# A change to a kernel

A Trainium2 kernel in Tile. Each change is traced through the code before it is run; then its result is given, and at the end why.

## The reference

~~~python
import math
import jax, jax.numpy as jnp
from jax import lax
import numpy as np
D_MODEL = 1024
BATCH = 1
SEQ = 512
DEPTH = 1
HEAD_DIM = 64
N_HEADS_FOX = 8
N_HEADS_DSA = 8
N_IDX_HEADS = 8
IDX_DIM = 64
TOPK_MAX = 256
Q_BLOCK = 128
N_BUCKETS = 32
MAX_DISTANCE = 128
D_FF = 2816
EPS = 1e-6
NEG_INF = -1e30
FOX_W = N_HEADS_FOX * HEAD_DIM
DSA_W = N_HEADS_DSA * HEAD_DIM
IDX_Q_W = N_IDX_HEADS * IDX_DIM
IN_SPLITS = (FOX_W, FOX_W, FOX_W, N_HEADS_FOX,
             DSA_W, HEAD_DIM, HEAD_DIM,
             IDX_Q_W, IDX_DIM, N_IDX_HEADS,
             D_MODEL, D_MODEL)
IN_WIDTH = 3 * FOX_W + N_HEADS_FOX + DSA_W + 2 * HEAD_DIM + IDX_Q_W + IDX_DIM + N_IDX_HEADS + 2 * D_MODEL
kernel_name = "hybrid_fox_dsa_macaron_gated"
def rms_norm(x, g):
    xf = x.astype(jnp.float32)
    y = xf * lax.rsqrt(jnp.mean(xf * xf, axis=-1, keepdims=True) + EPS)
    return (y * g.astype(jnp.float32)).astype(x.dtype)
def swiglu_ffn(x, g, w_gate, w_up, w_down):
    h = rms_norm(x, g)
    return (jax.nn.silu(h @ w_gate) * (h @ w_up)) @ w_down
def t5_causal_bucket(rel):
    max_exact = N_BUCKETS // 2
    relf = jnp.maximum(rel, 1).astype(jnp.float32)
    large = max_exact + (jnp.log(relf / max_exact) / math.log(MAX_DISTANCE / max_exact)
                         * (N_BUCKETS - max_exact)).astype(jnp.int32)
    large = jnp.minimum(large, N_BUCKETS - 1)
    return jnp.where(rel < max_exact, rel, large)
def split_columns(z):
    outs, off = [], 0
    for w in IN_SPLITS:
        outs.append(z[..., off:off + w])
        off += w
    return outs
def fox_attention(q, k, v, log_f):
    S = q.shape[1]
    cum = jnp.cumsum(log_f, axis=1).transpose(0, 2, 1)
    scale = HEAD_DIM ** -0.5
    outs = []
    for start in range(0, S, Q_BLOCK):
        end = start + Q_BLOCK
        logits = jnp.einsum('bqhd,bkhd->bhqk', q[:, start:end], k[:, :end]).astype(jnp.float32) * scale
        logits = logits + cum[:, :, start:end, None] - cum[:, :, None, :end]
        qpos = jnp.arange(start, end)[:, None]
        kpos = jnp.arange(end)[None, :]
        logits = jnp.where(kpos <= qpos, logits, NEG_INF)
        p = jax.nn.softmax(logits, axis=-1).astype(v.dtype)
        outs.append(jnp.einsum('bhqk,bkhd->bqhd', p, v[:, :end]))
    return jnp.concatenate(outs, axis=1)
def dsa_attention(q, k, v, q_idx, k_idx, w_idx, rel_bias):
    S = q.shape[1]
    topk = min(TOPK_MAX, S // 4)
    scale = HEAD_DIM ** -0.5
    idx_scale = IDX_DIM ** -0.5
    w = w_idx.astype(jnp.float32) * (N_IDX_HEADS ** -0.5)
    gather = jax.vmap(lambda arr, ind: arr[ind])
    outs = []
    for start in range(0, S, Q_BLOCK):
        end = start + Q_BLOCK
        n_keys = min(S, max(end, topk))
        qpos = jnp.arange(start, end)
        kpos = jnp.arange(n_keys)
        causal = kpos[None, :] <= qpos[:, None]
        s_idx = jax.nn.relu(jnp.einsum('bqhd,bkd->bqhk', q_idx[:, start:end],
                                       k_idx[:, :n_keys]).astype(jnp.float32) * idx_scale)
        score = jnp.einsum('bqhk,bqh->bqk', s_idx, w[:, start:end])
        score = jnp.where(causal[None], score, NEG_INF)
        _, sel = lax.top_k(score, topk)
        valid = sel <= qpos[None, :, None]
        k_sel = gather(k, sel)
        v_sel = gather(v, sel)
        logits = jnp.einsum('bqhd,bqkd->bhqk', q[:, start:end], k_sel).astype(jnp.float32) * scale
        bucket = t5_causal_bucket(jnp.maximum(qpos[None, :, None] - sel, 0))
        bias = rel_bias.astype(jnp.float32)[bucket]
        logits = logits + bias.transpose(0, 3, 1, 2)
        logits = jnp.where(valid[:, None], logits, NEG_INF)
        p = jax.nn.softmax(logits, axis=-1).astype(v.dtype)
        outs.append(jnp.einsum('bhqk,bqkd->bqhd', p, v_sel))
    return jnp.concatenate(outs, axis=1)
def setup_inputs(seed: int = 0) -> dict:
    key = jax.random.key(seed)
    ks = jax.random.split(key, 24)
    f32 = jnp.float32
    def dense(k, fan_in, fan_out):
        return jax.random.normal(k, (fan_in, fan_out), f32) * fan_in ** -0.5
    def gain(k, n):
        return 1.0 + 0.02 * jax.random.normal(k, (n,), f32)
    return {
        "x": jax.random.normal(ks[0], (BATCH, SEQ, D_MODEL), f32),
        "ffn1_norm": gain(ks[1], D_MODEL),
        "ffn1_w_gate": dense(ks[2], D_MODEL, D_FF),
        "ffn1_w_up": dense(ks[3], D_MODEL, D_FF),
        "ffn1_w_down": dense(ks[4], D_FF, D_MODEL),
        "mix_norm": gain(ks[5], D_MODEL),
        "w_in": dense(ks[6], D_MODEL, IN_WIDTH),
        "b_forget": 1.0 + 0.1 * jax.random.normal(ks[7], (N_HEADS_FOX,), f32),
        "fox_q_norm": gain(ks[8], HEAD_DIM),
        "fox_k_norm": gain(ks[9], HEAD_DIM),
        "dsa_q_norm": gain(ks[10], HEAD_DIM),
        "dsa_k_norm": gain(ks[11], HEAD_DIM),
        "rel_bias": 0.5 * jax.random.normal(ks[12], (N_BUCKETS, N_HEADS_DSA), f32),
        "w_branch_a": dense(ks[13], FOX_W, D_MODEL),
        "w_branch_b": dense(ks[14], DSA_W, D_MODEL),
        "w_out": dense(ks[15], D_MODEL, D_MODEL),
        "ffn2_norm": gain(ks[16], D_MODEL),
        "ffn2_w_gate": dense(ks[17], D_MODEL, D_FF),
        "ffn2_w_up": dense(ks[18], D_MODEL, D_FF),
        "ffn2_w_down": dense(ks[19], D_FF, D_MODEL),
    }
def reference(x, ffn1_norm, ffn1_w_gate, ffn1_w_up, ffn1_w_down, mix_norm, w_in, b_forget,
              fox_q_norm, fox_k_norm, dsa_q_norm, dsa_k_norm, rel_bias,
              w_branch_a, w_branch_b, w_out, ffn2_norm, ffn2_w_gate, ffn2_w_up, ffn2_w_down):
    B, S, _ = x.shape
    for _layer in range(DEPTH):
        x = x + 0.5 * swiglu_ffn(x, ffn1_norm, ffn1_w_gate, ffn1_w_up, ffn1_w_down)
        h = rms_norm(x, mix_norm)
        (fq, fk, fv, ff, dq, dk, dv, iq, ik, iw, ga, gb) = split_columns(h @ w_in)
        fq = rms_norm(fq.reshape(B, S, N_HEADS_FOX, HEAD_DIM), fox_q_norm)
        fk = rms_norm(fk.reshape(B, S, N_HEADS_FOX, HEAD_DIM), fox_k_norm)
        fv = fv.reshape(B, S, N_HEADS_FOX, HEAD_DIM)
        log_f = jax.nn.log_sigmoid((ff + b_forget).astype(jnp.float32))
        o_a = fox_attention(fq, fk, fv, log_f).reshape(B, S, FOX_W)
        dq = rms_norm(dq.reshape(B, S, N_HEADS_DSA, HEAD_DIM), dsa_q_norm)
        dk = rms_norm(dk, dsa_k_norm)
        iq = iq.reshape(B, S, N_IDX_HEADS, IDX_DIM)
        o_b = dsa_attention(dq, dk, dv, iq, ik, iw, rel_bias).reshape(B, S, DSA_W)
        merged = jax.nn.sigmoid(ga) * (o_a @ w_branch_a) + jax.nn.sigmoid(gb) * (o_b @ w_branch_b)
        x = x + merged @ w_out
        x = x + 0.5 * swiglu_ffn(x, ffn2_norm, ffn2_w_gate, ffn2_w_up, ffn2_w_down)
    return x
_drawn_inputs = setup_inputs
def setup_inputs(seed=0):
    import zlib
    import numpy as np
    out = dict(_drawn_inputs(seed))
    spreads = {}
    factors = {'ffn1_norm': 4.753,
     'mix_norm': 4.041,
     'b_forget': 4.808,
     'fox_q_norm': 8.0,
     'fox_k_norm': 8.0,
     'dsa_q_norm': 8.0,
     'dsa_k_norm': 8.0,
     'ffn2_norm': 7.522,
     'rel_bias': 3.072}
    for name, (base, spread) in spreads.items():
        noise = np.random.default_rng([zlib.crc32(name.encode()), seed]).standard_normal(out[name].shape)
        drawn = base * np.exp(spread * noise) if base else spread * noise
        out[name] = __import__('jax').numpy.asarray(drawn.astype(out[name].dtype))
    for name, factor in factors.items():
        out[name] = (out[name] * factor).astype(out[name].dtype)
    return out
~~~

## The kernel

This version passes the check below. Parts that the changes do not touch are left out, as marked.

~~~python
from contextlib import ExitStack, nullcontext
from itertools import chain, cycle
import numpy as np
import concourse.bass as bass
import concourse.tile as tile
from concourse import mybir
from concourse.masks import make_identity
from concourse._compat import with_exitstack
F32 = mybir.dt.float32
F32R = mybir.dt.float32r
AF = mybir.ActivationFunctionType
OP = mybir.AluOpType
AX = mybir.AxisListType
PSUM = bass.MemoryType.PSUM
P = 128
T = 512
NT = T // P
D = 1024
KD = D // P
DFF = 2816
KF = DFF // P
FILL = (2.1, 2.3, 2.0, 2.0, 1.7, 1.7, 1.7, 1.7, 2.0, 2.0, 1.4, 1.5, 1.2, 1.2, 1.9, 2.3)
FILL_LAST = 0.8
FILL_IX = 0.5
TOPK_PRE, TOPK_BEAT = 1.3, 1
W_COLS, W_AT = 1088, 8
EARLY_GATES = 4
MM = 0.64
WARM = 7
H = 8
DH = 64
TOPK = 128
EPS = 1e-6
# ... lines 34 to 41 stand in the diff
def tile_hybrid_layer(ctx: ExitStack, tc: tile.TileContext, a: dict):
    nc = tc.nc
    V, S, G, PE = nc.vector, nc.scalar, nc.gpsimd, nc.tensor
    ctx.enter_context(tc.manual_schedule(engines={mybir.EngineType.PE}))
    const = ctx.enter_context(tc.tile_pool(name="const", bufs=1))
    xpool = ctx.enter_context(tc.tile_pool(name="xpool", bufs=1))
    wpool = ctx.enter_context(tc.tile_pool(name="wpool", bufs=3))
    tmp = ctx.enter_context(tc.tile_pool(name="tmp", bufs=6))
    small = ctx.enter_context(tc.tile_pool(name="small", bufs=4))
    psum = ctx.enter_context(tc.tile_pool(name="psum", bufs=1, space=PSUM))
    acc_tags = [cycle(("acc0", "acc1", "acc2"))]
    def acc_tile(name, tag=None):
        return psum.tile([P, T], F32, tag=tag or next(acc_tags[0]), name=name)
    def tmp_tile(name):
        return tmp.tile([P, T], F32, tag="t", name=name)
    ones = const.tile([P, P], F32, name="ones")
    G.memset(ones, 1.0)
    idle = psum.tile([P, T], F32, tag="pt", bufs=2, name="idle")
    for _ in range(WARM):
# ... lines 61 to 64 left out
    G.memset(trin, 1.0)
    G.affine_select(out=trin, in_=trin, compare_op=OP.is_ge, fill=0.0, base=0,
                    pattern=[[1, P]], channel_multiplier=-1)
    cpos = const.tile([P, P], F32, name="cpos")
    G.memset(cpos, 0.0)
    G.affine_select(out=cpos, in_=cpos, compare_op=OP.is_ge, fill=BIG, base=0,
                    pattern=[[-1, P]], channel_multiplier=1)
    nhalf = const.tile([P, 8], F32, name="nhalf")
    G.memset(nhalf, -0.5)
    gains = const.tile([P, 3, KD], F32, name="gains")
    x = [const.tile([P, T], F32, name=f"x{d}") for d in range(KD)]
    hg = const.tile([P, 4], F32, name="hg")
    bf = const.tile([P, H], F32, name="bf")
    xh, xl = [None] * KD, [None] * KD
# ... lines 79 to 94 stand in the diff
        if raw is None:
            raw = raw_tile(next(raw_tags))
        wh, wl = (wpool.tile([P, W_COLS], F32R, tag=nm, name=nm)[:, at:at + 1024] for nm in ("wh", "wl"))
        with tc.high_priority(offset=1 if first else 30):
            nc.sync.dma_start(raw[:, :f].rearrange("p (n m) -> p n m", n=n), src)
            S.copy(wh[:, :f], raw[:, :f])
            if by_dma:
                S.mul(wl[:, :f], wh[:, :f].bitcast(F32), -1.0)
                added.append(G.dma_start(wl[:, :f].rearrange("p (n m) -> p n m", n=n), src, accum_op=OP.add))
            else:
                lo_eng[0].tensor_sub(wl[:, :f], raw[:, :f], wh[:, :f].bitcast(F32))
        return (wh[:, :f].rearrange("p (n m) -> p n m", n=n),
                wl[:, :f].rearrange("p (n m) -> p n m", n=n))
# ... lines 108 to 111 left out
    def prep(d, gi):
        g = gains[:, gi, d:d + 1]
        if d % 2 == 0:
            for i, (part, nm) in enumerate(((xh, "xh"), (xl, "xl"))):
                t = stream(HK * i + d // 2, F32R, nm)
                part[d], part[d + 1] = t[:, :T], t[:, T:]
        if first and d == 0:
            V.tensor_scalar(xh[d], x[d], g, None, op0=OP.mult)
        else:
            S.mul(xh[d], x[d], g)
        yield
        V.scalar_tensor_tensor(xl[d], x[d], g, xh[d].bitcast(F32), op0=OP.mult, op1=OP.subtract)
    def square(d):
        sq = tmp.tile([P, T], F32, tag="ssq", bufs=1, name="ssq") if d == 0 else tmp_tile("sq")
# ... lines 126 to 133 left out
    def norm_stats():
        ps = psum.tile([P, T], F32, tag="pt", bufs=2, name="ps_ssq")
# ... lines 136 to 138 left out
        V.tensor_scalar(v, ps[:, 0:NT], 1.0 / D, EPS, op0=OP.mult, op1=OP.add)
        r = small.tile([P, NT], F32, tag="rstd", bufs=2, name="rstd")
        G.tensor_tensor(r, v, nhalf[:, 0:NT], op=OP.pow)
        yield r
        pb = psum.tile([P, T], F32, tag="pt", bufs=2, name="ps_rb")
        for t in range(NT):
            PE.transpose(pb[:, t * P:(t + 1) * P], r[:, t:t + 1].to_broadcast([P, P]), ident)
        rb = tmp.tile([P, T], F32, tag="rb", bufs=1, name="rb")
        V.tensor_copy(rb, pb)
        yield rb
    def split_to(parts, src, behind=None):
        h, l = parts
        S.copy(h, src)
        with tc.issue_after(behind.ins) if behind else nullcontext():
            V.tensor_sub(l, src, h.bitcast(F32))
    def fm_product(w, name, midway={}, ps=None):
        ps = acc_tile(name) if ps is None else ps
        for k in range(KD):
            mm3(ps, w[0][:, k], w[1][:, k], xh[k], xl[k], k == 0, k == KD - 1)
            if k in midway:
                midway[k]()
        return ps
    def merge_in(d, ps, neg, lows, parts):
        k, g = d % HK, gains[:, 2, d:d + 1]
        lo, hi = slice(0, HT), slice(HT, T)
        cast = done = None
        def behind(ins):
            return tc.issue_after(ins.ins) if ins else nullcontext()
        def scaled(h, l, cols):
            with behind(cast):
                S.mul(h, x[d][:, cols], g)
            with behind(done):
                V.scalar_tensor_tensor(l, x[d][:, cols], g, h.bitcast(F32), op0=OP.mult, op1=OP.subtract)
        if d < HK:
            V.tensor_add(x[d], ps, x[d])
            xn, ta = tmp_tile("xn"), tmp_tile("ta")
            S.mul(xn[:, hi], x[d][:, hi], g)
            scaled(*parts["b1"], lo)
            V.scalar_tensor_tensor(ta[:, lo], x[d][:, lo], g, xn[:, hi], op0=OP.mult, op1=OP.subtract)
            lows[k] = xn, ta
            add_square(d)
            return None
        (xn, ta), tb = lows[k], tmp_tile("tb")
        V.tensor_add(x[d][:, hi], ps[:, hi], x[d][:, hi])
        first = V.scalar_tensor_tensor(tb[:, lo], x[d][:, hi], neg, ta[:, lo], op0=OP.mult, op1=OP.subtract)
        with behind(first):
            V.tensor_add(x[d][:, lo], ps[:, lo], x[d][:, lo])
        h, l = parts["tb"]
        cast = S.copy(h[:, lo], tb[:, lo])
        V.scalar_tensor_tensor(ta[:, hi], x[d][:, hi], g, xn[:, hi], op0=OP.mult, op1=OP.subtract)
        done = V.tensor_sub(l[:, lo], tb[:, lo], h[:, lo].bitcast(F32))
        with behind(done):
            V.scalar_tensor_tensor(tb[:, hi], x[d][:, lo], neg, tb[:, lo], op0=OP.mult, op1=OP.subtract)
        split_to(parts["ta"], ta, done)
        split_to([z[:, hi] for z in parts["tb"]], tb[:, hi], done)
        scaled(*parts["b2"], slice(0, T))
        with behind(cast):
            sq = square(d)
        with behind(done):
# ... lines 198 to 221 stand in the diff
                              if j < 3 else [stream(6 + i, F32R, "ax") for i in range(2)])
                return [t[:, f % 2 * T:f % 2 * T + T] for t in act[q]]
            def split_act(f, u, late):
                h, l = act_tiles(f)
                S.copy(h, u)
                if late:
                    S.mul(l, h.bitcast(F32), -1.0)
                    G.dma_start(l, u, accum_op=OP.add)
                else:
                    V.tensor_sub(l, u, h.bitcast(F32))
            def activate(f, pg, pu, rb):
                g = tmp_tile("g")
                V.tensor_mul(g, pg, rb)
                S.activation(g, g, AF.Silu)
# ... lines 236 to 280 stand in the diff
                def run(w):
# ... lines 282 to 294 stand in the diff
                def view(ps):
                    return ps.rearrange("p (m t) -> p m t", m=2)
                def product(bank, w, b, start):
                    wh, wl = (z.rearrange("p (m k c) -> p m k c", m=2, k=HK) for z in w)
                    for m in range(2):
                        for k in range(HK):
# ... lines 301 to 308 stand in the diff
                def gu_tile():
                    return stream(2 + next(gu_at), F32, "gu").rearrange("p (m t) -> p m t", m=2)
                def split_a():
                    t["s1"] = stream(0, F32, "s1")
                    V.tensor_add(t["s1"], raw["c"][0], raw["d"][0])
                    return split_w(raw["a"][0])
                def split_s2():
# ... lines 316 to 335 stand in the diff
                    t["c1"] = tmp_tile("c1")
                    S.copy(t["c1"], t["A"])
# ... lines 338 to 344 stand in the diff
                def run_s1(w):
                    t["C"] = acc_tile("pC")
# ... lines 347 to 356 stand in the diff
                    V.scalar_tensor_tensor(t["gu2"][:, :, HT:], view(t["C"]), -1.0, view(u3), op0=OP.mult, op1=OP.subtract)
                def run_b(w):
                    product(t["A"], w, moving("b2", 0), False)
                    S.copy(t["gu1"][:, :, :HT], view(t["A"]))
                def run_d(w):
                    product(t["B"], w, moving("tb", 1), False)
                    V.scalar_tensor_tensor(t["gu2"][:, :, :HT], view(t["B"]), -1.0, view(t["c1"]), op0=OP.mult, op1=OP.subtract)
                    finish(2 * q + 1, t["gu2"])
                def run_s4(w):
                    product(t["C"], w, moving("b2", 1), False)
                    V.tensor_add(t["gu1"][:, :, HT:], view(t["C"]), view(t["u2"]))
                    finish(2 * q, t["gu1"])
                load = {z: (z, 0, wp[q - plains // 2, i]) for i, z in enumerate("abcd")}
                return [Step(raw, [load["c"], load["d"], load["a"]], split_a, run_a),
# ... lines 371 to 388 stand in the diff
                    else:
                        V.scalar_tensor_tensor(x[d][:, cols], ps, 0.5, x[d][:, cols], op0=OP.mult, op1=OP.add)
# ... lines 391 to 403 stand in the diff
                        ps = acc_tile("pd")[:, cols]
                        products(w, ps, order, cols)
                        update(d, ps, cols)
# ... lines 407 to 416 stand in the diff
                steps += [plain(wd[d][:, lo:hi], hi - lo, run_down(d, lo, hi, open_downs)) for d in range(KD)]
                steps[1 - KD].ahead = 2
            if first:
                pg[0], pu = acc_tile("pg"), acc_tile("pu")
                for ks in ((0, 1), (2, 3), (4, 5), (6, 7)):
                    for k in ks:
                        for ps, w in zip((pg[0], pu), first):
                            PE.matmul(ps, w[k][0], xh[k], start=k == 0, stop=False)
                        for ps, w in zip((pg[0], pu), first):
                            PE.matmul(ps, w[k][1], xh[k], start=False, stop=False)
                    for k in ks:
                        for ps, w in zip((pg[0], pu), first):
# ... lines 429 to 435 stand in the diff
                free.remove(tag)
                used.append(tag)
                t = ap.tile([P, 1024], F32, tag=tag, name=tag) if tag in ("rd", "re") else raw_tile(tag)
                steps[i].raw[key] = t, tag
                nc.sync.dma_start(t[:, :f * P].rearrange("p (n m) -> p n m", n=f) if f else t, src)
            def look_ahead(i, ahead=None):
                for j in range(i, min(i + (ahead or steps[i].ahead), len(steps))):
                    if j not in ws:
                        while queue and queue[0][0] <= j:
                            load()
                        ws[j] = steps[j].split()
                        free.update(steps[j].raw[z][1] for z in steps[j].frees)
                while not ahead and queue and queue[0][0] <= i + 6 and free:
                    load()
            if first:
                first.clear()
                with tc.manual_schedule(engines={mybir.EngineType.SP, mybir.EngineType.Activation,
                                                 mybir.EngineType.DVE}):
                    for j, ds in ((1, range(1, 5)), (2, range(5, KD))):
                        look_ahead(0, j)
                        for d in ds:
                            hold[0] = add_square(d)
                    V.tensor_scalar(gq, hg[:, 0:2], -0.125, None, op0=OP.mult)
            for i, st in enumerate(steps):
# ... lines 460 to 471 stand in the diff
        raws = {}
        def fetch(src, lo, hi, eng=nc.sync):
            raws[src, lo] = raw = bp.tile([P, 1024], F32, name=f"{src}{lo}")[:, :(hi - lo) * P]
            eng.dma_start(raw.rearrange("p (n m) -> p n m", m=P), a[src][0][:, lo:hi])
        def fetch_x(d, eng=nc.sync):
            eng.dma_start(x[d], a["x"][:, d, :])
        def split_both(lo):
            for src in ("w_gate1", "w_up1"):
                parts = [bp.tile(list(raws[src, lo].shape), F32R, name=f"{src}{lo}{i}") for i in "hl"]
                S.copy(parts[0], raws[src, lo])
                raws[src, lo] = raws[src, lo], parts
            yield
            for dst, src in zip(first, ("w_gate1", "w_up1")):
                raw, (wh, wl) = raws[src, lo]
                V.tensor_sub(wl, raw, wh.bitcast(F32))
                dst += [(wh[:, at:at + P], wl[:, at:at + P]) for at in range(0, wh.shape[1], P)]
# ... lines 488 to 491 left out
        nc.sync.dma_start(gains, a["gains"])
        fetch_x(1)
        for src in ("w_gate1", "w_up1"):
            fetch(src, 2, 4)
        for d in (2, 3):
            fetch_x(d)
        for src in ("w_gate1", "w_up1"):
            fetch(src, 4, 8)
        for d in range(4, KD):
            fetch_x(d)
        both, prepped = {lo: split_both(lo) for lo in (0, 2, 4)}, [prep(d, 0) for d in range(KD)]
        next(both[0])
        next(prepped[0])
        next(both[0])
        next(prepped[1])
        for d in (0, 1):
            next(prepped[d], 0)
        for lo, ds in ((2, (2, 3)), (4, (4, 5, 6, 7))):
            for _ in range(2):
                next(both[lo])
            for d in ds:
                for _ in range(2):
                    next(prepped[d], 0)
# ... lines 515 to 518 left out
    ffn(1, lambda d, cols: (list(prep(d, 1)), add_square(d)))
    with ExitStack() as merge_ctx, ExitStack() as mix_ctx, ExitStack() as att_ctx:
        mp = mix_ctx.enter_context(tc.tile_pool(name="mix", bufs=1))
        at = att_ctx.enter_context(tc.tile_pool(name="att", bufs=1))
        lo_eng[0] = G
        norm = norm_stats()
        rt = rb = None
        tn, fv, iq, pA, ga, gb = {}, {}, [], [], [], []
        sg = at.tile([P, NT, S_W - 128], F32, name="sg")
        sd = [at.tile([P, NT, 2, DH], F32, tag="cb", bufs=2, name="sd") for _ in range(2)]
# ... lines 529 to 533 left out
        dram = att_ctx.enter_context(tc.tile_pool(name="dram", bufs=1, space=bass.MemoryType.DRAM))
# ... lines 535 to 538 left out
        def mark(ins, late):
            marks.append((prod.total + late, ins))
        def evac_split(ps, g, hi, lo):
            S.mul(hi, ps, g)
            mark(V.scalar_tensor_tensor(lo, ps, g, hi.bitcast(F32), op0=OP.mult, op1=OP.subtract), 1.0)
        def qk_scale(src, nh):
            sq = tmp_tile("sqh")
            S.activation(sq[:, :nh * DH], src, AF.Square)
            ss = small.tile([P, 8], F32, tag="ss", name="ss")
            V.tensor_reduce(ss[:, :nh], sq[:, :nh * DH].rearrange("p (h d) -> p h d", d=DH), axis=AX.X, op=OP.add)
            ins = V.tensor_scalar(ss[:, :nh], ss[:, :nh], 1.0 / DH, EPS, op0=OP.mult, op1=OP.add)
            mark(ins, 3.5)
            r = small.tile([P, 8], F32, tag="rh", name="rh")
            G.tensor_tensor(r[:, :nh], ss[:, :nh], nhalf[:, :nh], op=OP.pow)
            return r
        def transposed(cols, name, tag=None):
            ps = acc_tile(name, tag) if tag else psum.tile([P, T], F32, tag="pt", bufs=2, name=name)
            for t in range(NT):
                PE.transpose(ps[:, t * P:(t + 1) * P], cols(t), ident)
            return ps
        def stack_split(ps, nm):
            out = []
            for hf in range(2):
                own, oth = sides(hf)
                st = at.tile([P, T], F32R, tag=nm[hf], bufs=2, name="st")
                S.copy(st[own], ps[own])
                V.tensor_sub(st[oth], ps[own], st[own].bitcast(F32))
                out.append(st)
            return out
        def sides(hf):
            return slice(hf * DH, hf * DH + DH), slice(DH - hf * DH, P - hf * DH)
        def split_own(ps, g, own, hi, lo):
# ... lines 571 to 576 left out
        def fm_proj(w, moving, kn, done):
            def run():
                ps = acc_tile("ps_f")
                wh, wl = w()
# ... lines 581 to 587 left out
        def tm_proj(ws, cols, done):
            def run():
                ps = [acc_tile("ps_t")[:, :2 * cols].rearrange("p (u c) -> p u c", u=2) for _ in range(2)]
                for c in range(2):
                    wh, wl = ws[c]()
# ... lines 593 to 603 left out
        def weight(src, n, m, at=0, by_dma=False):
# ... lines 605 to 638 left out
        def values(hf):
            def done(ps):
                for t in range(NT):
                    vt = mp.tile([P, 4, P], F32R, tag=f"r{2 * t + hf}", name="fv")
                    src = ps[t // 2][:, t % 2].rearrange("p (h d) -> p h d", d=DH)
# ... lines 644 to 674 left out
        class Products:
# ... lines 676 to 687 left out
            def run(self, us, upto=None):
# ... lines 689 to 700 left out
        rb = next(norm)
# ... lines 702 to 704 left out
        ps = transposed(lambda t: sd[1][:, t].rearrange("p a d -> p (a d)"), "ps_ik")
# ... lines 706 to 833 left out
        def get_q(g):
            nm, c = ("fq", g // 2) if g < H else ("dq", g // 2 - 4)
# ... lines 836 to 857 left out
        def get_bias(g):
            cb = at.tile([P, T], F32, tag="cb", bufs=2, name="cb")
            nc.sync.dma_start(cb, cum_rows[g:g + 1, :].to_broadcast([P, T]) if g < H else a["rel"][g - H])
            def bias(i):
                n = P * (i + 1)
                b = tmp_tile("b")
                if g < H:
                    with tc.issue_after(added[-2].ins) if g == 0 else nullcontext():
                        G.tensor_scalar(b[:, :n], cb[:, :n], 1.0, ncum[:, i, g:g + 1], op0=OP.mult, op1=OP.add)
                    G.affine_select(out=b[:, i * P:n], in_=b[:, i * P:n], compare_op=OP.is_ge, fill=BIG, base=0,
                                    pattern=[[-1, P]], channel_multiplier=1)
                else:
                    G.tensor_sub(b[:, :n], sc[i] if i else cpos, cb[:, T - n:T])
# ... lines 871 to 873 left out
        plan = [(16.3, lambda: ahead.update(k=get_k(0))),
                (17.2, lambda: [next(g, 0) for g in later]),
                (18.8, lambda: next(later[1], 0)),
# ... lines 877 to 879 left out
        while prod.at < 8:
            prod.run(MM, 8)
# ... lines 882 to 889 left out
        def value_step(g, j):
            nonlocal flipped, po, oB
            new = (g, j, *flip(j, probs[g])) if g < 2 * H else None
            if flipped:
                fg, fj, ph, pl = flipped
                if fj == 0:
                    po = psum.tile([P, T], F32, tag="acc2" if fg > H and fg % 2 else "pv", name="po")
# ... lines 897 to 902 left out
                if fj == NT - 1:
                    if fg == H:
                        prod.finish(n_fox + EARLY_GATES + KD)
# ... lines 906 to 911 left out
        for g in range(2 * H):
            lo_eng[0] = G if g < 2 else V
# ... lines 914 to 917 left out
            st = [small.tile([P, NT], F32, tag=nm, name=nm) for nm in ("mn", "rs")]
            for s in range(NT):
# ... lines 920 to 924 left out
                prod.run(FILL[g], limit(g, s))
                topk_run(TOPK_BEAT)
                if g == H - 1 and s == NT - 1:
                    for _ in topk:
# ... lines 929 to 936 left out
        for g, j in ((14, 3), (15, 0), (15, 1), (15, 2), (15, 3), (16, 0)):
            value_step(g, j)
            prod.run(FILL_LAST)
# ... lines 940 to 942 left out
        with tc.tile_pool(name="late", bufs=1, side="right") as lp:
            mh, ml = [], []
            for d in range(4, KD):
                ps = fm_product(load_w(a["w_gb"][d], KD, P), "ps_gb")
                g = (mp.tile([P, T], F32, tag="kl", bufs=3, name="gb") if d < 6 else
                     lp.tile([P, T], F32, name=f"gb{d}"))
                V.tensor_mul(g, ps, rb)
                gb.append(g)
            for d in range(KD):
                sa = lp.tile([P, T], F32, tag="sa", bufs=2, name="sa")
                S.activation(sa, ga[d], AF.Sigmoid)
                V.tensor_mul(pA[d], pA[d], sa)
            for d in range(KD):
                wh, wl = load_w(a["w_bb"][d], 4, P)
                ps = acc_tile("ps_bb")
                for k in range(4):
                    mm3(ps, wh[:, k], wl[:, k], oB[0][k], oB[1][k], k == 0, k == 3)
                S.activation(gb[d], gb[d], AF.Sigmoid)
                m = tmp_tile("m")
                V.tensor_mul(m, ps, gb[d])
                V.tensor_add(m, m, pA[d])
                mh.append(lp.tile([P, T], F32R, name=f"mh{d}"))
                ml.append(lp.tile([P, T], F32R, name=f"ml{d}"))
# ... lines 966 to 982 stand in the diff
    k, n = w.shape
    return w.reshape(k // P, P, n // P, P).transpose(2, 1, 0, 3)
def _tm(w):
    k, n = w.shape
    return w.reshape(k // P, P, n).transpose(1, 0, 2)
def _tm256(w):
    k, n = w.shape
    return w.reshape(k // P, P, n // 256, 256).transpose(2, 1, 0, 3)
def _bucket(rel):
    rel = np.asarray(rel)
    me = 16
# ... lines 994 to 996 left out
def _layout(x, ffn1_norm, ffn1_w_gate, ffn1_w_up, ffn1_w_down, mix_norm, w_in, b_forget,
# ... lines 998 to 1000 left out
    o["x"] = x.reshape(T, KD, P).transpose(2, 1, 0)
    o["gains"] = np.stack([g.reshape(KD, P).T for g in (ffn1_norm, mix_norm, ffn2_norm)], axis=1)
    o["hgain"] = np.stack([np.concatenate([g, g]) for g in (fox_q_norm, dsa_q_norm, fox_k_norm, dsa_k_norm)], axis=1)
    o["bforget"] = np.broadcast_to(b_forget, (P, H))
    for n, (g, u, dn) in ((1, (ffn1_w_gate, ffn1_w_up, ffn1_w_down)), (2, (ffn2_w_gate, ffn2_w_up, ffn2_w_down))):
        if PLAIN[n]:
            o[f"w_gate{n}"] = _fm(g)[:PLAIN[n]]
            o[f"w_up{n}"] = _fm(u)[:PLAIN[n]]
        gu = np.stack([_fm(w)[PLAIN[n]:].reshape(-1, 2, P, 2, HK, P) for w in (g, u)])
        o[f"w_pair{n}"] = gu.transpose(1, 2, 4, 3, 0, 5, 6).reshape(-1, 4, P, 2 * HK * P)
        o[f"w_down{n}"] = _fm(dn)
    c = lambda lo, hi: w_in[:, lo:hi]
# ... lines 1013 to 1026 left out
def kernel(**inputs):
# ... lines 1028 to 1036 left out
    aps["y"] = nc.dram_tensor("out_0_dram", (P, KD, T), F32, kind="ExternalOutput").ap()
# ... lines 1038 to 1042 left out
~~~

## The check

Each version is built for the chip and then run in the instruction-level simulator with its race detector on. The run must end, and the outputs must be finite and agree with the reference within bounds. A version can fail by a data race, a semaphore race, a deadlock, NaN or inf, wrong values, a read of memory that it has not written, or a refusal by the build. The simulator fills memory that was never written with NaN and refuses most reads of bytes that still belong to an earlier tile. Tile gives a tile its slot at its first write; tiles of one tag take their slots in the order in which the code first writes them, while other ready work may be reordered; a deadlock over slots is found when the kernel is built.

## Change 1, to the kernel above

~~~diff
--- before.py
+++ after.py
@@ -34,8 +34,8 @@
 BIG = 1e30
 S_W = 208
 GA = ("g_ffn1", "g_mix", "g_ffn2")
-GROUPS = ((0, 8), (8, 16), (16, 22))
-PLAIN = {1: 6, 2: 0}
+GROUPS = {1: ((0, 4), (4, 10), (10, 16), (16, 22)), 2: ((0, 8), (8, 16), (16, 22))}
+PLAIN = {1: 4, 2: 0}
 HT = T // 2
 HK = KD // 2
 @with_exitstack
@@ -79,16 +79,16 @@
     def stream(i, dtype, name):
         return xpool.tile([P, 2 * T], dtype, tag=f"X{i}", name=name)
     ssq = [None]
-    lo_eng, added, hold = [V], [], [None]
+    lo_eng, added, newest, hold = [V], [], [None, None], [None]
     first = None
     raw_tags = cycle(("ra", "rb", "rc"))
     def raw_tile(tag):
         return wpool.tile([P, 1024], F32, tag=tag, bufs=1, name=tag)
     def split_w(raw, f=1024, at=0):
         wh, wl = (wpool.tile([P, W_COLS], F32R, tag=nm, name=nm)[:, at:at + 1024] for nm in ("wh", "wl"))
-        S.copy(wh[:, :f], raw[:, :f])
+        newest[0] = S.copy(wh[:, :f], raw[:, :f])
         with tc.issue_after(hold[0].ins) if hold[0] else nullcontext():
-            V.tensor_sub(wl[:, :f], raw[:, :f], wh[:, :f].bitcast(F32))
+            newest[1] = V.tensor_sub(wl[:, :f], raw[:, :f], wh[:, :f].bitcast(F32))
         return wh, wl
     def load_w(src, n, m, raw=None, at=0, by_dma=False):
         f = n * m
@@ -198,24 +198,25 @@
             add_square(d, sq)
         return done
     def halves(pool):
-        pool.tile([P, 8], F32, name="pad")
-        return {nm: [pool.tile([P, HK * cols], F32R, name=nm + i).rearrange("p (k t) -> p k t", k=HK) for i in "hl"]
+        neg = pool.tile([P, KD], F32, name="neg")
+        return neg, {nm: [pool.tile([P, HK * cols], F32R, name=nm + i).rearrange("p (k t) -> p k t", k=HK) for i in "hl"]
                 for nm, cols in (("b1", HT), ("tb", T), ("ta", T), ("b2", T))}
     def ffn(n, nxt, parts=lambda d: [slice(0, T)], ops=None, behind=None):
         wg, wu, wp, wd = (a.get(f"w_{nm}{n}") for nm in ("gate", "up", "pair", "down"))
-        merged = ops is not None
+        late_start = ops is not None
         plains = PLAIN[n]
         with ExitStack() as ffn_ctx:
             ap = ffn_ctx.enter_context(tc.tile_pool(name=f"ffn{n}", bufs=1))
             act = {}
-            if merged:
+            if late_start:
                 ap.tile([P, 56], F32, name="pad")
             else:
-                ops = halves(ffn_ctx.enter_context(tc.tile_pool(name=f"halves{n}", bufs=1)))
+                neg, ops = halves(ffn_ctx.enter_context(tc.tile_pool(name=f"halves{n}", bufs=1)))
+                V.tensor_scalar(neg, gains[:, 0], -1.0, None, op0=OP.mult)
             def part(nm, k):
                 return [t[:, k] for t in ops[nm]]
             def act_tiles(f):
-                q, lo = f // 2, next(lo for lo, hi in GROUPS if lo <= f < hi)
+                q, lo = f // 2, next(lo for lo, hi in GROUPS[n] if lo <= f < hi)
                 j = q - lo // 2
                 if q not in act:
                     act[q] = ([ap.tile([P, 2 * T], F32R, tag=f"a{j}{i}", name=f"a{i}") for i in "hl"]
@@ -236,45 +237,73 @@
                 u = tmp_tile("u")
                 V.tensor_mul(u, pu, rb)
                 V.tensor_mul(u, u, g)
-                split_act(f, u, 1 < f < plains)
+                split_act(f, u, f < plains - 1)
+            def by(engine):
+                return tc.issue_after(newest[engine is V].ins)
             def combine(k):
-                xn = ap.tile([P, 2 * T], F32, tag="rd", name="xn")
-                lo, hi = xn[:, :T], xn[:, T:]
-                for dst, d in ((lo, k), (hi, k + HK)):
-                    V.scalar_tensor_tensor(dst, x[d], gains[:, 0, d:d + 1], rbs[0], op0=OP.mult, op1=OP.mult)
-                split_to(part("b1", k), lo[:, :HT])
+                lo, hi = slice(0, HT), slice(HT, T)
+                d, e = k, k + HK
+                gd, ge, ne = gains[:, 0, d:d + 1], gains[:, 0, e:e + 1], neg[:, e:e + 1]
+                xn, ta, tb = (ap.tile([P, T], F32, tag=nm, bufs=2, name=nm) for nm in ("xn", "ta", "tb"))
+                def less(out, a, g, b):
+                    with by(V):
+                        V.scalar_tensor_tensor(out, a, g, b, op0=OP.mult, op1=OP.subtract)
+                def scale(out, a, g):
+                    with by(S):
+                        S.mul(out, a, g)
+                def cast(nm, src):
+                    h, l = part(nm, k)
+                    with by(S):
+                        S.copy(h, src)
+                    with by(V):
+                        V.tensor_sub(l, src, h.bitcast(F32))
+                def scaled(nm, d, cols):
+                    h, l = part(nm, k)
+                    scale(h, x[d][:, cols], gains[:, 0, d:d + 1])
+                    less(l, x[d][:, cols], gains[:, 0, d:d + 1], h.bitcast(F32))
+                scale(xn[:, hi], x[d][:, hi], gd)
+                scaled("b1", d, lo)
+                less(ta[:, lo], x[d][:, lo], gd, xn[:, hi])
+                less(tb[:, lo], x[e][:, hi], ne, ta[:, lo])
+                less(ta[:, hi], x[e][:, hi], ge, xn[:, hi])
+                less(tb[:, hi], x[e][:, lo], ne, tb[:, lo])
                 yield
-                ta, tb = tmp_tile("ta"), tmp_tile("tb")
-                V.tensor_sub(ta[:, :HT], lo[:, :HT], lo[:, HT:])
-                V.scalar_tensor_tensor(tb[:, :HT], ta[:, :HT], -1.0, hi[:, HT:], op0=OP.mult, op1=OP.subtract)
-                V.tensor_sub(ta[:, HT:], hi[:, HT:], lo[:, HT:])
-                V.scalar_tensor_tensor(tb[:, HT:], tb[:, :HT], -1.0, hi[:, :HT], op0=OP.mult, op1=OP.subtract)
-                split_to(part("tb", k), tb)
+                cast("tb", tb)
+                cast("ta", ta)
                 yield
-                split_to(part("ta", k), ta)
-                split_to(part("b2", k), hi)
+                scaled("b2", e, slice(0, T))
                 yield
             def moving(nm, half):
                 sl = slice(half * HT, half * HT + HT)
                 return [t if nm == "b1" else t[:, :, sl] for t in ops[nm]]
-            combos = None if merged else chain(*(combine(k) for k in range(HK)))
+            combos = None if late_start else chain(*(combine(k) for k in range(HK)))
             held, pair0, rbs = [], [], []
             stats = norm_stats()
             mid = {5: lambda: next(stats), 7: lambda: held.append(next(stats))}
+            def half_rb():
+                rbs.append(ap.tile([P, T], F32, name="rbh"))
+                S.mul(rbs[0], held[0], 0.5)
             class Step:
                 ahead = 3
                 def __init__(self, raw, loads, split, run, frees=""):
                     self.raw, self.loads, self.split, self.run, self.frees = raw, loads, split, run, frees
-            free = {"ra", "rb", "rc", "re"} | ({"rd"} if merged else set())
-            def plain(src, f, run):
+            free = {"ra", "rb", "rc", "rd", "re"}
+            def plain(src, f, run, by_dma=False):
                 raw = {}
                 def split():
+                    if by_dma:
+                        wh, wl = (wpool.tile([P, W_COLS], F32R, tag=nm, name=nm)[:, :f * P] for nm in ("wh", "wl"))
+                        S.copy(wh, raw["a"][0][:, :f * P])
+                        newest[0] = S.mul(wl, wh.bitcast(F32), -1.0)
+                        wh, wl = (t.rearrange("p (n m) -> p n m", n=f) for t in (wh, wl))
+                        G.dma_start(wl, src, accum_op=OP.add)
+                        return wh, wl
                     return [t[:, :f * P].rearrange("p (n m) -> p n m", n=f) for t in split_w(raw["a"][0], f * P)]
                 return Step(raw, [("a", f, src)], split, run, "a")
             pg = [None]
             def run_gate(f):
                 def run(w):
-                    spare = psum.tile([P, T], F32, tag="s", bufs=2, name="pg2") if (n, f) == (1, 2) else None
+                    spare = psum.tile([P, T], F32, tag="s", bufs=2, name="pg2") if f > 1 else None
                     pg[0] = fm_product(w, "pg", ps=spare)
                 return run
             def run_up(f):
@@ -282,13 +311,13 @@
                     if f == 1:
                         pu = fm_product(w, "pu", mid, psum.tile([P, T], F32, tag="s", bufs=2, name="pu1"))
                         activate(0, *pair0, held[0])
-                        rbs.append(held[0])
+                        half_rb()
                     else:
-                        pu = fm_product(w, "pu")
+                        pu = fm_product(w, "pu", ps=psum.tile([P, T], F32, tag="s", bufs=2, name="pu3") if f == 3 else None)
                     if f == 0:
                         pair0.extend((pg[0], pu))
                     else:
-                        activate(f, pg[0], pu, rbs[0])
+                        activate(f, pg[0], pu, held[0])
                 return run
             def pair_steps(q, last):
                 t, raw = {}, {}
@@ -301,8 +330,7 @@
                             mm3(bank[:, m * HT:(m + 1) * HT], wh[:, m, k], wl[:, m, k], b[0][:, k], b[1][:, k],
                                 start and m == 0 and k == 0, m == 1 and k == HK - 1, skip_group_check=not start)
                 def finish(f, gu):
-                    if merged:
-                        V.tensor_mul(gu[:, 0], gu[:, 0], held[0])
+                    V.tensor_mul(gu[:, 0], gu[:, 0], held[0])
                     S.activation(gu[:, 0], gu[:, 0], AF.Silu)
                     V.tensor_mul(gu[:, 1], gu[:, 1], gu[:, 0])
                     split_act(f, gu[:, 1], not last)
@@ -316,20 +344,14 @@
                     t["s2"] = stream(1, F32, "s2")
                     V.tensor_add(t["s2"], t["s1"], raw["a"][0])
                     w = split_w(t["s2"])
-                    if merged:
-                        G.dma_start(t["s2"], load["b"][2], accum_op=OP.add)
+                    G.dma_start(t["s2"], load["b"][2], accum_op=OP.add)
                     return w
                 def split_s1():
-                    with tc.issue_after(behind.ins) if merged and q == 0 else nullcontext():
+                    with tc.issue_after(behind.ins) if behind and q == 0 else nullcontext():
                         return split_w(t["s1"])
                 def split_s3():
                     V.tensor_add(raw["c"][0], raw["c"][0], raw["a"][0])
                     return split_w(raw["c"][0])
-                def split_s4():
-                    if merged:
-                        return split_w(t["s2"])
-                    V.tensor_add(t["s2"], t["s2"], raw["b"][0])
-                    return split_w(t["s2"])
                 def run_a(w):
                     t["A"] = acc_tile("pA")
                     product(t["A"], w, moving("b1", 0), True)
@@ -338,7 +360,7 @@
                 def run_s2(w):
                     t["B"] = acc_tile("pB")
                     product(t["B"], w, moving("tb", 0), True)
-                    if merged and q == 0:
+                    if late_start and q == 0:
                         next(stats)
                     t["u2"] = tmp_tile("u2")
                     V.tensor_add(t["u2"], t["B"], t["c1"])
@@ -347,10 +369,9 @@
                     product(t["C"], w, moving("ta", 0), True)
                 def run_s3(w):
                     product(t["B"], w, moving("ta", 1), False)
-                    if merged and q == 0:
+                    if late_start and q == 0:
                         held.append(next(stats))
-                        rbs.append(ap.tile([P, T], F32, name="rbh"))
-                        S.mul(rbs[0], held[0], 0.5)
+                        half_rb()
                     u3 = tmp_tile("u3")
                     V.tensor_add(u3, t["B"], t["c1"])
                     t["gu1"], t["gu2"] = gu_tile(), gu_tile()
@@ -371,18 +392,19 @@
                         Step(raw, [], split_s2, run_s2),
                         Step(raw, [load["b"]], split_s1, run_s1),
                         Step(raw, [], split_s3, run_s3, "ac"),
-                        Step(raw, [], lambda: split_w(raw["b"][0]), run_b, "b" if merged else ""),
+                        Step(raw, [], lambda: split_w(raw["b"][0]), run_b, "b"),
                         Step(raw, [], lambda: split_w(raw["d"][0]), run_d, "d"),
-                        Step(raw, [], split_s4, run_s4, "" if merged else "b")]
+                        Step(raw, [], lambda: split_w(t["s2"]), run_s4)]
             def run_down(d, lo, hi, open_downs):
-                order = [k for k in range(hi - lo - 2)] + [hi - lo - 1, hi - lo - 2]
+                newest, opens = (1, 3) if hi == plains else (2, 2)
+                order = [k for k in range(hi - lo - newest)] + [hi - lo - 1, hi - lo - 2][:newest]
                 end = hi == KF
                 def products(w, ps, ks, cols):
                     for k in ks:
                         h, l = act_tiles(lo + k)
                         mm3(ps, w[0][:, k], w[1][:, k], h[:, cols], l[:, cols], k == order[0], k == order[-1])
                 def update(d, ps, cols):
-                    if merged:
+                    if hi > plains:
                         yd = tmp_tile("yd")[:, cols]
                         V.tensor_mul(yd, ps, rbs[0][:, cols])
                         V.tensor_add(x[d][:, cols], x[d][:, cols], yd)
@@ -391,13 +413,13 @@
                     if end:
                         nxt(d, cols)
                 def run(w):
-                    if d < 2:
+                    if d < opens:
                         ps = acc_tile("pd")
-                        products(w, ps, order[:-2], slice(0, T))
+                        products(w, ps, order[:-newest], slice(0, T))
                         open_downs.append((d, w, ps))
-                        if d == 1:
+                        if d == opens - 1:
                             for e, w, ps in open_downs:
-                                products(w, ps, order[-2:], slice(0, T))
+                                products(w, ps, order[-newest:], slice(0, T))
                                 update(e, ps, slice(0, T))
                         return
                     for cols in parts(d) if end else [slice(0, T)]:
@@ -407,10 +429,10 @@
                 return run
             steps = []
             gu_at = cycle(range(4))
-            for lo, hi in GROUPS:
+            for lo, hi in GROUPS[n]:
                 for f in range(lo, min(hi, plains)):
                     if f or not first:
-                        steps += [plain(wg[f], KD, run_gate(f)), plain(wu[f], KD, run_up(f))]
+                        steps += [plain(wg[f], KD, run_gate(f), f == 3), plain(wu[f], KD, run_up(f), f == 3)]
                 for q in range(max(lo, plains) // 2, hi // 2):
                     steps += pair_steps(q, 2 * q + 2 == hi)
                 open_downs = []
@@ -429,7 +451,7 @@
                             PE.matmul(ps, w[k][0], xl[k], start=False, stop=k == KD - 1)
                 pair0.extend((pg[0], pu))
             queue = [(i, ld) for i, st in enumerate(steps) for ld in st.loads]
-            ws, used = {}, [*(next(raw_tags) for _ in range(3)), "rd", "re"] if merged else []
+            ws, used = {}, [*(next(raw_tags) for _ in range(3)), "rd", "re"] if late_start else []
             def load():
                 i, (key, f, src) = queue.pop(0)
                 tag = max(sorted(free), key=lambda z: used[::-1].index(z) if z in used else len(used))
@@ -460,12 +482,8 @@
                 look_ahead(i)
                 hold[0] = None
                 st.run(ws[i])
-                if rbs and combos:
-                    for _ in range(2):
-                        if next(combos, "end") == "end":
-                            combos = None
-                            free.add("rd")
-                            break
+                for _ in range(1 + (i > 5) if combos else 0):
+                    next(combos, None)
     first = [[], []]
     with tc.tile_pool(name="begin", bufs=1) as bp, tc.manual_schedule(
             engines={mybir.EngineType.SP, mybir.EngineType.Activation, mybir.EngineType.DVE}):
@@ -966,17 +984,16 @@
                 S.copy(mh[d], m)
                 V.tensor_sub(ml[d], m, mh[d].bitcast(F32))
             mix_ctx.close()
-            ops = halves(merge_ctx.enter_context(tc.tile_pool(name="halves2", bufs=1)))
-            gneg = lp.tile([P, KD], F32, name="gneg")
-            V.tensor_scalar(gneg, gains[:, 2], -1.0, None, op0=OP.mult)
+            neg, ops = halves(merge_ctx.enter_context(tc.tile_pool(name="halves2", bufs=1)))
+            V.tensor_scalar(neg, gains[:, 2], -1.0, None, op0=OP.mult)
             lows, last = {}, None
             for d in [k + o for k in range(HK) for o in (0, HK)]:
                 wh, wl = load_w(a["w_out"][d], KD, P)
                 ps = acc_tile("ps_out")
                 for k in range(KD):
                     mm3(ps, wh[:, k], wl[:, k], mh[k], ml[k], k == 0, k == KD - 1)
-                last = merge_in(d, ps, gneg[:, d:d + 1], lows, {nm: [z[:, d % HK] for z in ops[nm]] for nm in ops})
-            lp.tile([P, 24], F32, name="pad")
+                last = merge_in(d, ps, neg[:, d:d + 1], lows, {nm: [z[:, d % HK] for z in ops[nm]] for nm in ops})
+            lp.tile([P, 32], F32, name="pad")
         ffn(2, lambda d, cols: nc.sync.dma_start(a["y"][:, d, cols], x[d][:, cols]),
             lambda d: [slice(0, T)] if d < KD - 1 else [slice(0, T // 2), slice(T // 2, T)], ops, last)
 def _fm(w):
~~~

### Trace

1. Hunks in order.
- Constants: `GROUPS` becomes per-FFN; `PLAIN[1]` goes from 6 to 4.
- `split_w`: records `newest[0]` (ScalarE) and `newest[1]` (VectorE).
- `halves`: the unwritten pad becomes `neg` [P,8].
- `combine`: works from raw `x`, with `xn`, `ta`, `tb` in `ap`, bufs=2.
- `half_rb`: new tile `rbh` in FFN1. Tag `rd` is always free for loads.
- `plain`: a `by_dma` form for f=3. PSUM tag `s` takes more gates and ups.
- Pair steps: FFN1 follows the former merged path, scaled by `held[0]`; `s4` is read from `t["s2"]`.
- `run_down`: `newest, opens` are (1,3) or (2,2).
- Main loop: combos run from i=0.
- End: `gneg` moves to `neg`; the pad in `lp` goes from 24 to 32 columns.

2. Indices. FFN1 groups (0,4),(4,10),(10,16),(16,22) give pairs q=2..10. `_layout` slices `[PLAIN[n]:]`, leaving 18 column blocks, so 9 pairs; `wp[q - plains // 2, i]` runs 0..8. In FFN1, j = q - lo//2 in `act_tiles` stays in 0..2, so streams X6 and X7 are no longer used for its acts. The local `newest` in `run_down` shadows the list only there; `by` and `plain.split` still see the list. Every printed use of `merged` has been renamed.

3. Algebra of `combine`. Old `tb[lo]` = -ta - hi[HT:]; new is x[e][hi]*ne - ta[lo], with ne = -g, so equal up to rb. `ta[hi]` = x[e][hi]*ge - xn[hi] and `tb[hi]` = x[e][lo]*ne - tb[lo] also match. Only `xn[:, hi]` is written and only it is read. `neg` is written by `V.tensor_scalar(neg, gains[:, 0], -1.0, ...)` before any combine.

4. Where does the missing rb return? Gate: `finish` multiplies `gu[:, 0]` by `held[0]` before Silu. Up: `update` multiplies by `rbs[0]` = 0.5*rb when `hi > plains`. For hi=4 it takes the plain 0.5, and `activate` had already applied `held[0]` to both factors. f=1 uses `held[0]` after `mid` at k=7 fills it. The scale is applied once everywhere.

5. Does a down update alter `x` before a combine reads it? Steps 0..5 are plains f=1..3, steps 6..13 the first downs. Each combine has three yields, so 12 `next` calls in all. i=0..5 make 6: k=0,1 finished. i=6 makes two: k=2 parts 1 and 2. i=7: k=2 part 3, k=3 part 1. i=8: k=3 parts 2 and 3. Updates of d=0,1,2 are emitted in `run` at i=8 (`d == opens - 1`); the remaining combine part reads only x[7]. x[2] was read at i=6, x[6] at i=7, x[3] at i=7. x[3] is updated at i=9. Every read precedes its update in the code, and Tile tracks the write after read.

6. Slots of `wh`/`wl`, bufs=3, with three open downs. Steps 6, 7, 8 hold all three until `run(8)`. `steps[1 - KD].ahead = 2` belongs to d=1, step 7, so step 7 splits only through 8. Step 8 has ahead 3 and writes splits 9 and 10 before `run(8)`. Does this lock? Splits 9 and 10 wait for the releases of 6 and 7, which come from matmuls of step 8. Those need splits 6..8, the act tiles and banks, none of which needs split 9. Order within the tag stays 9 after 8. TensorE alone is manually ordered here, so ready work on ScalarE and VectorE can go ahead of the waiting splits. No cycle closes.

7. Do the `by` edges make one? At i=6 and i=7 the newest split is 8; at i=8 it is 10. The combines after split 10 feed pairs from step 14, not step 8. The updates of x[0..2] do not wait on them. All edges point backwards in the code. At i=0 both entries of `newest` are set, because steps 0..2 have been split by `split_w`.

8. PSUM. Tag `s` takes pu1, pg(f=2), pg(f=3), pu3. The third waits for `activate(1)`, the fourth for `activate(2)`; both are emitted earlier and depend on finished products. Acc tags: pg0, pu0, then pg1, pu2 on acc0 after `activate(0)`; the three `pd` tiles take acc1, acc2, acc0, three distinct banks.

9. The `by_dma` weights. `wh` is cast from raw, `wl` = -wh, then `G.dma_start(wl, src, accum_op=OP.add)` on GpSimd. The Trainium skill's DMA page ties accumulation to that queue, which holds here. `wg[3]` is [P,8,128], matching the rearranged 1024 columns. Tile orders the mul, the DMA and the matmuls on the same tile. The acts of f=0..2 use the same form.

10. Raw tags. A pair holds c, d, a, b, four of five. `look_ahead` frees a,c at s3, b at run_b, d at run_d; by the time the next pair's step is demanded, all are back. Loads leave the queue in order, so b always precedes the next pair's c. `t["s1"]` takes X0 at split 14, emitted at i=12, after the last use of `xh` at step 5.

11. Space in FFN1, bytes per partition. xpool 32768; wpool 6*4352 + 3*4096 = 38400; tmp 8*2048 = 16384; const about 18656. FFN pool: acts 24576, rd and re 8192, xn/ta/tb 12288, rbh 2048, sum 47104. Halves 57344 + 32. Total 210688. The Trainium skill's SBUF page gives about 208 KiB usable, leaving about 2,100 for `small`. Its printed tags (rstd, ss, rh, mn, rs) take about 576; a few are in unprinted lines. It appears to fit, narrowly.

12. `lp`: `gneg` 32 bytes plus pad 96 equals the new pad of 128, so addresses there stay. `neg` of FFN2 takes the old pad's bytes and is written before `merge_in` reads it.

13. Weighing. No race, wrong index or cycle was found. The riskiest new access is the combine's read of `x` beside the first downs, closed by the call count with `opens` = 3. What remains is the tight SBUF total and the splits at step 8 emitted before the release of their slots. A pass is forecast.

Verdict before the run: it passes the check (chance of passing: 75 in 100).

### Result

The version passed the check.

## Why change 1 passed

A near version gave wrong values:

~~~text
output 0 (1, 512, 1024): relative error 1.354e+00 (under 2e-2 is asked for); farthest at (0, 429, 863): 123.69795227050781 for -31.68962860107422
~~~

From that version to this one:

~~~diff
--- before.py
+++ after.py
@@ -483,5 +483,5 @@
                 hold[0] = None
                 st.run(ws[i])
-                if combos:
+                for _ in range(1 + (i > 5) if combos else 0):
                     next(combos, None)
     first = [[], []]
~~~

The risk is `combine` reading raw `x[d]` across the first down steps, which add to `x` in place. With FFN1's f=0 already run, steps 0 to 5 are the plain gates and ups of f=1 to 3, and steps 6 to 13 are the downs of d=0 to 7. Each `combine(k)` has three yields. `opens` = 3 makes step 8 update `x[0]`, `x[1]` and `x[2]`; step 9 then updates `x[3]`.

`for _ in range(1 + (i > 5) if combos else 0)` makes one advance per step for i=0 to 5 and two from i=6. The first part of k=3, the only part that reads `x[3]`, therefore runs at i=7, and all 12 parts are done at i=8.

The near version advanced once per step, so that part ran at i=9, after `st.run(ws[9])` had emitted the update of `x[3]`. `xn`, `b1` and `ta` for k=3 then took a partly updated residual while `rb` belonged to the old one. That is ordered, finite and wrong, which fits its "relative error 1.354e+00". `x[7]` is still safe there: k=3 ends at i=11, and its update comes at step 13.

The rule comes from the code: Tile keeps the written order of a read and a later write, so the emission order must itself be right.

On a chip. No chip run of this version is shown, and a pass in the simulator leaves that open.

The trace in hindsight. Step 5 decided it: it asks whether a down update alters `x` before a combine reads it, and its call counts recount correctly, with k=3 part 1 at i=7 against the update of `x[3]` at i=9. One loose statement is false: step 2's "Every printed use of `merged` has been renamed"; in `finish` the test is removed and in `update` it becomes `hi > plains`, with no effect on the verdict. Step 11's total of 210688 recounts, but its `const` and `small` parts rest partly on left-out lines. The pass settles that space doubt for the build, and the slot doubt of steps 6 and 13.

To carry over. When a change makes a lazily advanced generator read a buffer that later steps update in place, count its advances per step and check that each read is emitted before the update of that same index.
